# A change to a kernel

A Trainium2 kernel in Tile. Each change is traced through the code before it is run; then its result is given, and at the end why.

## The inputs

From the reference program:

~~~python
D_MODEL = 1024
BATCH = 1
SEQ = 256
DEPTH = 2
HEAD_DIM = 64
N_HEADS_A = D_MODEL // (2 * HEAD_DIM)
N_HEADS_B = D_MODEL // (2 * HEAD_DIM)
N_HEADS_C = D_MODEL // (2 * HEAD_DIM)
A_WIDTH = N_HEADS_A * HEAD_DIM
B_WIDTH = N_HEADS_B * HEAD_DIM
HYB_IN = 3 * A_WIDTH + 3 * B_WIDTH + N_HEADS_B
DIFF_QK = 2 * N_HEADS_C * HEAD_DIM
DIFF_V = N_HEADS_C * 2 * HEAD_DIM
D_FF = 2816
CONV_WIDTH = 3
ROPE_THETA = 10000.0
DILATED_PATTERNS = ((128, 1), (512, 4), (2048, 16))
BLOCK_Q = 128
NORM_EPS = 1e-6
SUBLN_EPS = 1e-5
N_EVEN = (DEPTH + 1) // 2
N_ODD = DEPTH // 2
CHUNK = 64
Q_BLOCK = 128
EPS = 1e-6
A_HEADS = 8
A_NOPE = 64
A_ROPE = 32
A_VDIM = 64
A_QLORA = 256
A_KVLORA = 128
B_HEADS = 4
B_DIM = 64
POOL_WINDOWS = (2, 4, 8, 16)
POOL_CH = 64
A_WIDTH_2 = A_HEADS * A_VDIM
B_WIDTH_2 = B_HEADS * B_DIM
C_WIDTH = len(POOL_WINDOWS) * POOL_CH
D_MIX = A_WIDTH_2 + B_WIDTH_2 + C_WIDTH
A_IN = A_QLORA + A_KVLORA + A_ROPE
B_IN = 3 * B_WIDTH_2
D_IN = A_IN + B_IN + C_WIDTH
def setup_inputs(seed=0):
    out = dict(first_inputs(seed))
    for name, value in second_inputs(seed + 1).items():
        if name != "x":
            out[name + "_2"] = value
    return out
def setup_inputs(seed=0):
    import zlib
    import numpy as np
    out = dict(_drawn_inputs(seed))
    spreads = {}
    factors = {'q_norm_g_2': 5.3,
     'kv_norm_g_2': 3.049,
     'final_g_2': 21.821,
     'pool_scale_2': 2.824,
     'b_group_2': 15.222}
    for name, (base, spread) in spreads.items():
        noise = np.random.default_rng([zlib.crc32(name.encode()), seed]).standard_normal(out[name].shape)
        drawn = base * np.exp(spread * noise) if base else spread * noise
        out[name] = __import__('jax').numpy.asarray(drawn.astype(out[name].dtype))
    for name, factor in factors.items():
        out[name] = (out[name] * factor).astype(out[name].dtype)
    return out
~~~

## The kernel

This version passes the check below. Parts that the changes do not touch are left out, as marked.

~~~python
import math
from contextlib import ExitStack, contextmanager, nullcontext
import numpy as np
import concourse.bass as bass
import concourse.tile as tile
from concourse import mybir
from concourse._compat import with_exitstack
F32 = mybir.dt.float32
F32R = mybir.dt.float32r
BF = mybir.dt.bfloat16
I32 = mybir.dt.int32
AF = mybir.ActivationFunctionType
OP = mybir.AluOpType
AX = mybir.AxisListType
PSUM = bass.MemoryType.PSUM
P = 128
S = 256
NT = 2
D = 1024
KD = D // P
# ... lines 21 to 34 stand in the diff
    def add(name, a, part=1):
        a = np.asarray(a, f).reshape(P, -1)
        offs[name] = (part, sum(c.shape[1] for c in cols[part]), a.shape[1])
        cols[part].append(a)
    i = np.arange(P)
    add("ident", np.eye(P), 0)
    def by_tile(t):
        return t.reshape(NT, P, -1).transpose(1, 0, 2)
    inv = (f(1.0) / (f(10000.0) ** (np.arange(0, 64, 2, dtype=f) / f(64)))).astype(f)
    ang = (np.arange(S, dtype=f)[:, None] * inv[None, :]).astype(f)
    cos, sin = np.cos(ang).astype(f), np.sin(ang).astype(f)
    cs = np.concatenate([cos, cos], 1)
    sn = np.concatenate([-sin, sin], 1)
# ... lines 48 to 51 left out
    qp, kp = np.arange(S)[:, None], np.arange(S)[None, :]
    dlt = qp - kp
    cnt = (dlt <= 128).astype(int) + (dlt % 4 == 0) + (dlt % 16 == 0)
    cnt = np.where(dlt >= 0, cnt, 0)
    lm = np.where(cnt > 0, np.log(np.maximum(cnt, 1)), NEG).astype(f)
    add("maskA", np.concatenate([lm[:P, :P], lm[P:, :]], 1))
    def diag(m):
        return np.concatenate([m, np.zeros((P, P)), m], 1)
    add("causal", diag(np.where(i[None, :] <= i[:, None], 0.0, NEG)))
    tri = (i[:, None] <= i[None, :]).astype(f)
    add("ntri", -np.concatenate([tri, np.ones((P, P), f)], 1))
    sel = np.zeros((P, 8), f)
# ... lines 64 to 66 left out
    inv = (f(10000.0) ** (-np.arange(0, 32, 2, dtype=f) / f(32))).astype(f)
    ang = (np.arange(S, dtype=f)[:, None] * inv[None, :]).astype(f)
    cos, sin = np.cos(ang).astype(f), np.sin(ang).astype(f)
    cs = np.concatenate([cos, cos], 1)
    sn = np.concatenate([-sin, sin], 1)
    sc = f(96.0 ** -0.5)
    add("ropeq", np.tile(np.concatenate([cs, -sn], 1).T * sc, (2, 1)), 2)
    add("cosk2", by_tile(cs), 2)
    add("sink2", by_tile(sn), 2)
    add("chunk", diag(np.where(i[None, :] // 64 <= i[:, None] // 64, 0.0, NEG)), 2)
    add("strictT", np.where(i[:, None] < i[None, :], 0.0, NEG), 4)
    add("below", i[:, None] < i[None, :], 4)
    add("nge", -(i[:, None] >= i[None, :]).astype(f), 2)
    pool = np.zeros((4, S, S), f)
    for g, w in enumerate((2, 4, 8, 16)):
        for t in range(S):
            lo = max(0, t - w + 1)
            pool[g, lo:t + 1, t] = f(1.0) / f(min(t + 1, w))
# ... lines 85 to 90 stand in the diff
_GAINS = ["ffn_norm", "norm1_g_2", "norm2_g_2", "final_norm", "q_norm_g_2", "kv_norm_g_2", "pool_scale_2", "diff_subln"]
def halves(qkT):
    return [(qkT[s, 0, :], qkT[s, 1, :]) for s in (slice(0, 64), slice(64, 128))]
class Net:
    def __init__(self, ctx, tc, a, out):
        self.tc, self.nc, self.a, self.out = tc, tc.nc, a, out
        nc = self.nc
        pool = lambda name, bufs=1, **kw: ctx.enter_context(tc.tile_pool(name=name, bufs=bufs, **kw))
        self.cp = pool("consts")
        self.acc = pool("acc", 4, space=PSUM)
        self.ps = pool("ps", 2, space=PSUM)
        self.sm = pool("small", 2)
        self.h = self.cp.tile([P, NT, D], F32, name="h")
# ... lines 104 to 107 left out
        for tt in range(NT):
# ... lines 109 to 112 left out
        self.mw, self.ready = [], []
        self.feed = lambda: None
    def load_gains(self, names, eng=None):
        nc = self.nc
        views = [self.a[n] if len(self.a[n].shape) > 1 else self.a[n].rearrange("(o n) -> o n", o=1) for n in names]
        m = sum(v.shape[0] * v.shape[1] // P for v in views)
        t = self.cp.tile([P, m], F32, name="gains%d" % len(names))
        with self.pool("rows") as pl:
            rows = pl.tile([m, P], F32, name="rows")
            c = 0
            for name, v in zip(names, views):
                n = v.shape[1] // P
                (eng or nc.sync).dma_start(rows[c:c + v.shape[0] * n], v.rearrange("l (k p) -> (l k) p", p=P))
                for l in range(v.shape[0]):
                    self.gains[name, l] = t[:, c:c + n]
                    c += n
            pt = self.ps.tile([P, m], F32, name="pb")
# ... lines 130 to 133 left out
    def load_const(self, part, pool, **kw):
        self.const[part] = pool.tile(list(_CONST[part].shape), F32, name="const%d" % part, **kw)
        self.nc.sync.dma_start(self.const[part], self.a["consts%d" % part])
    def c(self, name):
        part, o, n = _OFF[name]
        return self.const[part][:, o:o + n]
    def pool(self, name, bufs=1, side="left"):
        return self.tc.tile_pool(name=name, bufs=bufs, side=side, reuse_waits="tile")
# ... lines 142 to 157 left out
    def masks(self):
# ... lines 159 to 164 left out
        self.identb, self.onesb, self.none = mk("identb", BF), mk("onesb", BF), self.cp.tile([P, 1], F32, name="none")
# ... lines 166 to 183 left out
    def weights(self, srcs, shape, t=None):
        if t is None:
            t = self.wp.tile([P, 2048], F32, name="x")
        v = t[:, :int(np.prod(shape))].rearrange("p (a b) -> p a b", a=shape[0])
        c = 0
        for src in srcs:
            self.nc.sync.dma_start(v[:, :, c:c + src.shape[2]], src)
            c += src.shape[2]
        return v
# ... lines 193 to 197 left out
        for dst, of in parts or [(v, lambda t: t)]:
# ... lines 199 to 201 left out
    def split_w(self, srcs, shape, n=1, eng=None):
# ... lines 203 to 207 left out
        of = w.rearrange("p a b -> p (a b)")
# ... lines 209 to 249 left out
        for hf in range(2):
# ... lines 251 to 258 left out
    def prep_T(self, pool, g, bufs=2):
# ... lines 260 to 271 left out
    def big(self, pl, bufs=2):
# ... lines 273 to 278 left out
        ps = [self.acc.tile([P, 512], F32, name="acc") for _ in range(NT)]
# ... lines 280 to 300 left out
        ps = [[self.acc.tile([P, 512], F32, name="acc") for _ in range(2)] for _ in range(NT)]
# ... lines 302 to 316 left out
        for hf in range(2):
# ... lines 318 to 320 left out
    def rope(self, x, d, tt, kind, r):
        nc = self.nc
        _, nh, w = x.shape
# ... lines 324 to 336 left out
        pt = self.ps.tile([P, 2, S], F32, name="pb")
# ... lines 338 to 353 left out
        for tt, (c0, c1) in enumerate(((0, 128), (128, 384))):
# ... lines 355 to 363 left out
        for tt, (c0, c1) in enumerate(((0, 128), (128, 384))):
# ... lines 365 to 368 left out
        pt = self.ps.tile([P, 384], F32, name="pb")
# ... lines 370 to 374 left out
    def pv_pair(self, pTs, v, hi, lo):
        nc = self.nc
        po = self.ps.tile([P, S], F32, name="pb")
# ... lines 378 to 385 left out
    def hybrid(self):
        nc, a = self.nc, self.a
        w = a["hyb_w_in"][0]
        with self.pool("hyb") as pl:
# ... lines 390 to 393 left out
            first = self.proj_chunk(nT, w, [(0, 512)])
# ... lines 395 to 397 left out
            rs = self.stats()
# ... lines 399 to 405 left out
            sl = lambda hp: slice(hp * P, hp * P + P)
# ... lines 407 to 416 left out
            mask = self.c("maskA")
# ... lines 418 to 441 left out
            pc = self.ps.tile([P, S], F32, name="pb")
# ... lines 443 to 452 left out
            mask = self.c("causal")
# ... lines 454 to 469 left out
    def diff(self):
# ... lines 471 to 473 left out
        with self.pool("diff") as pl:
# ... lines 475 to 478 left out
            with self.behind():
                rs = self.stats()
# ... lines 481 to 495 left out
            mask = self.c("causal")
# ... lines 497 to 515 left out
    def diff_heads(self, pl, q, k, v, mask, nlam, gs, g, oT, finish):
        nc = self.nc
        o = pl.tile([P, NT, 2, P], F32, name="o", bufs=2)
        ps = []
# ... lines 520 to 532 left out
        for hh in range(2):
            c = slice(hh * P, hh * P + P)
            pT = self.probs_T(ps[hh])
            po = self.ps.tile([P, NT, P], F32, name="pb")
# ... lines 537 to 543 left out
        nc.vector.tensor_reduce(ss, sq, axis=AX.X, op=OP.add)
        r = self.rstd(ss.rearrange("p t h -> p (t h)"), P, 1e-5, "rsd")
        r = r.rearrange("p (t h) -> p t h", t=NT)
        for tt in range(NT):
            nc.vector.tensor_tensor(o[:, tt], o[:, tt], r[:, tt, :, None].to_broadcast([P, 2, P]), OP.mult)
        def finish():
            pt = self.ps.tile([P, 2, S], F32, name="pb")
# ... lines 551 to 556 left out
    def ffn(self, l):
        nc, a = self.nc, self.a
        wu, wd = a["ffn_w_up"][l], a["ffn_w_down"][l]
        NF = FF // P
        NG = NF // 2
        with self.pool("ffn", 2) as pl:
            cw = pl.tile([4 * NF, P], F32, name="cw", bufs=1)
# ... lines 564 to 567 left out
            with self.behind():
                rs = self.stats()
            rB = self.row_of(rs, pl)
            rB = rB.to_broadcast([P, 2, S])
            pt = self.ps.tile([P, 4 * NF], F32, name="pb")
            nc.tensor.transpose(pt, cw, self.ident[0:4 * NF, 0:4 * NF])
            cv = pl.tile([P, 4, NF], F32, name="cv", bufs=1)
            nc.vector.tensor_copy(cv.rearrange("p j f -> p (j f)"), pt)
            po = [[self.acc.tile([P, 512], F32, name="acc") for _ in range(2)] for _ in range(NT)]
            def up(g):
                with self.behind(nT_split) if g == 1 else nullcontext():
                    ws = [self.split_w([wu[:, o + g * 256:o + g * 256 + 256].rearrange("(k p) n -> p k n", p=P)],
                                       (KD, 256), 2 if g == 0 else 1, nc.gpsimd if g == 0 and o else None) for o in (0, FF)]
                pg = self.ps.tile([P, 2, S], F32, name="pa")
                pu = self.ps.tile([P, 2, S], F32, name="pb")
# ... lines 583 to 593 left out
                for f in range(2):
                    sc = lambda j: cv[:, j, 2 * g + f:2 * g + f + 1]
# ... lines 596 to 607 left out
            def down(g, hid):
                wh, wl = self.split_w([wd[g * 256:g * 256 + 256, :].rearrange("(k p) n -> p k n", p=P)], (2, D))
                for hf in range(2):
                    for tt in range(NT):
                        for f in range(2):
                            t = slice(tt * P, tt * P + P)
                            n = slice(hf * 512, hf * 512 + 512)
                            self.mm3(po[tt][hf], (hid[0][:, f, t], hid[1][:, f, t]), (wh[:, f, n], wl[:, f, n]),
                                     start=g == 0 and f == 0, stop=g == NG - 1 and f == 1)
            prev = None
            for g in range(NG):
                hid = up(g)
                if prev is not None:
# ... lines 621 to 623 left out
            self.residual(po)
    def mixer2(self, l):
        nc, a = self.nc, self.a
        w = a["w_in_2"][l]
        with self.pool("hring2", 2) as self.hp, self.pool("mixT") as pt, \
# ... lines 629 to 632 left out
            if l == 0:
                g1 = self.g01
            v = self.mw.pop(0)
            self.ready = [self.split(v[:, k:k + 2]) for k in (0, 2)]
            with self.behind() if l == 0 else nullcontext():
                nT = self.prep_T(pt, g1, 1)
                rs = self.stats()
            if l == 0:
                with self.tc.issue_after(self.lo.ins):
# ... lines 642 to 648 stand in the diff
                rs = r3
            rB = self.row_of(rs, pl)
            gq, gkv, gp = self.g("q_norm_g_2", l), self.g("kv_norm_g_2", l), self.g("pool_scale_2", l)
            pw = pl.tile([P, 2, P], F32, name="pw")
            nc.gpsimd.memset(pw, 0.0)
            for r in range(2):
                nc.scalar.dma_start(pw[r * 64:r * 64 + 64, :, r * 64:r * 64 + 64],
                                    a["pool_w_2"][l].rearrange("(g r) c d -> r c g d", r=2)[r])
            ps = self.proj_chunk(nT, w, [(0, 416)], 2)
            kr = pl.tile([P, NT, 2, 64], F32, name="kr")
            cn = pl.tile([P, NT, 384], F32, name="cn")
            for tt in range(NT):
                ss = self.sm.tile([P, 2], F32, name="ss2")
                for j, (c0, c1) in enumerate(((0, 256), (256, 384))):
                    nc.scalar.activation(cn[:, tt, c0:c1], ps[tt][:, c0:c1], AF.Square, scale=rs[:, tt:tt + 1],
                                         accum_out=ss[:, j:j + 1])
                r = self.rstd(ss, [256, 128], EPS, "rs2")
                for j, (c0, c1) in enumerate(((0, 256), (256, 384))):
                    nc.vector.tensor_scalar(cn[:, tt, c0:c1], ps[tt][:, c0:c1], rs[:, tt:tt + 1], r[:, j:j + 1],
                                            op0=OP.mult, op1=OP.mult)
                self.rope(ps[tt][:, None, 384:416], kr[:, tt, 0:1, 0:32], tt, "k2", rs[:, tt:tt + 1])
# ... lines 670 to 673 left out
            for j, scale in ((0, 0.125), (1, 1.0)):
                po = self.acc.tile([P, 2, S], F32, name="acc")
                wj = self.mw.pop(0)
                for hp in range(2):
                    wh, wl = self.split(wj[:, :, hp * P:hp * P + P])
                    for k in range(KD):
                        self.mm3(po[:, hp, :], (wh[:, k, :], wl[:, k, :]), (nT[0][:, k, :], nT[1][:, k, :]),
                                 start=k == 0, stop=k == KD - 1)
                self.feed()
                t = pl.tile([P, 2, S], F32, name="qkb%d" % j)
                nc.vector.scalar_tensor_tensor(t, po, scale, rB.to_broadcast([P, 2, S]), op0=OP.mult, op1=OP.mult)
                qkb.append(t)
            cT = pl.tile([P, 2, 3, S], F32R, name="cT")
            cT = [cT[:, j] for j in range(2)]
            pq = self.ps.tile([P, 2, S], F32, name="pb")
            pk = self.ps.tile([P, 2, S], F32, name="pb")
            for tt in range(NT):
                t = slice(tt * P, tt * P + P)
                for k in range(3):
                    nc.tensor.transpose(pq[:, k, t] if k < 2 else pk[:, 0, t], cn[:, tt, k * P:(k + 1) * P],
                                        self.ident)
                nc.tensor.transpose(pk[:, 1, t], kr[:, tt].rearrange("p a b -> p (a b)"), self.ident)
            for k in range(3):
                self.split_act(cT[0][:, k, :], cT[1][:, k, :], pq[:, k, :] if k < 2 else pk[:, 0, :],
# ... lines 698 to 709 left out
            for hp in range(4):
# ... lines 711 to 717 left out
                po = self.ps.tile([P, 2, S], F32, name="pa")
                for part in range(2):
                    for k in range(2):
                        c = 512 * k + 256 * part + P * (hp % 2)
                        x = [t[:, c:c + P] for t in uq]
                        self.mm3(po[:, part, :], x, (cT[0][:, k, :], cT[1][:, k, :]), start=k == 0, stop=k == 1)
                for s, r in ((lo, 0), (hi, 1)):
                    nc.scalar.activation(Q[s, hp, r, :], po[s, 0, :], AF.Copy, scale=96.0 ** -0.5)
                    nc.vector.tensor_tensor(Q[s, hp, 1 - r, :], po[s, 1, :], rope[s, :], OP.mult)
            v = pl.tile([P, NT, 512], F32, name="v2")
            wk = self.split(self.mw.pop(0), 1024, [
                (lambda t: t.rearrange("p (a h c) -> p a h c", a=2, h=8),
                 lambda t: t[:, 0].rearrange("p (h a c) -> p a h c", a=2, h=8))])
            self.feed()
            ck = [t[:, 2, :] for t in cT]
            for j in range(2):
                po = self.acc.tile([P, 2, S], F32, name="acc")
                for i in range(2):
                    h = 4 * j + 2 * i
                    self.mm3(po[:, i, :], [t[:, 64 * h:64 * h + P] for t in wk], ck, start=True, stop=True)
                nc.scalar.activation(K[lo, 2 * j:2 * j + 2, 0, :], po[lo], AF.Copy)
                nc.vector.tensor_copy(K[hi, 2 * j:2 * j + 2, 1, :], po[hi])
            for tt in range(NT):
                po = self.acc.tile([P, 512], F32, name="acc")
                self.mm3(po, [t[:, tt * P:tt * P + P] for t in ck], [t[:, 512:] for t in wk], start=True,
                         stop=True)
                nc.scalar.activation(v[:, tt, :], po, AF.Copy)
            mask = self.c("chunk")
            self.spool = self.acc
            latent = lambda hp: [self.probs(sc, mask) for sc in self.scores([(Q[:, hp, r], K[:, hp, r]) for r in range(2)])]
            first = latent(0), stick0
            vb, u = (pl.tile([P, NT, 256], F32, name=name) for name in ("vb2", "u2"))
            ps = self.proj_chunk(nT, w, [(928, 512)], 2)
            for tt in range(NT):
                nc.scalar.activation(vb[:, tt, :], ps[tt][:, 0:256], AF.Copy, scale=rs[:, tt:tt + 1])
                nc.scalar.activation(u[:, tt, :], ps[tt][:, 256:512], AF.Copy, scale=rs[:, tt:tt + 1])
            oT = self.big(pt, 1)
            for hp, stick in ((0, 0), (1, 1), (2, None), (3, None)):
                pTs = latent(hp) if hp else first[0]
                self.pv_pair(pTs, v[:, :, hp * P:hp * P + P], oT[0][:, hp, :], oT[1][:, hp, :])
                if stick is not None:
                    pTs = self.stick_pair(stick, qkb) if stick else first[1]
                    c = 4 + stick
                    self.pv_pair(pTs, vb[:, :, stick * P:stick * P + P], oT[0][:, c, :], oT[1][:, c, :])
            self.spool = None
            self.pooling(pl, pw, u, gp, oT)
            self.out_proj(oT, None, 1)
        self.feed = lambda: None
    def mixer_weights(self, l):
        a = self.a
        rows = lambda w, k0, k, c0, c1: w[k0 * P:(k0 + k) * P, c0:c1].rearrange("(k p) n -> p k n", p=P)
        w, wo = a["w_in_2"][l], a["w_out_2"][l]
        ws = ([rows(w, k0, 4, 0, 416) for k0 in (0, 4)] + [rows(w, 0, KD, c, c + 256) for c in (416, 672)] +
# ... lines 771 to 799 stand in the diff
        for tt in range(NT):
            nc.tensor.matmul(pr[:, tt * P:(tt + 1) * P], rs[:, tt:tt + 1].to_broadcast([P, P]), self.ident,
                             start=True, stop=True)
        rB = pool.tile([P, 1, S], F32, name="rB", bufs=1)
        nc.vector.tensor_copy(rB[:, 0, :], pr)
        return rB
    def stick_pair(self, hp, qkb):
        nc = self.nc
        below, nge = self.belowb, self.c("nge")
        pTs = []
        for r in range(2):
            s = slice(r * 64, r * 64 + 64)
# ... lines 812 to 816 left out
            e = self.wk.tile([P, 384], F32, name="p", bufs=4)
# ... lines 818 to 821 left out
            for c0 in (0, 256):
                nc.vector.tensor_tensor(e[:, c0:c0 + P], e[:, c0:c0 + P], below, OP.mult)
            nc.tensor.matmul(z, nge, e, start=False, stop=True, skip_group_check=True)
            nc.tensor.matmul(z[:, 128:256], self.none.to_broadcast([P, P]), e[:, 256:384], start=False, stop=True, skip_group_check=True)
            for c0 in (0, 256):
                nc.tensor.matmul(z[:, c0:c0 + P], self.identb, self.strictb, start=False, stop=True,
                                 skip_group_check=True)
            aT = self.wk.tile([P, 384], F32, name="pT", bufs=4)
            nc.scalar.activation(aT, z, AF.Exp)
            pTs.append(aT)
        return pTs
    def pooling(self, pl, pw, u, gp, oT):
        nc = self.nc
        self.load_const(3, pl, tag="cT")
        pm = self.c("pool").rearrange("p (g n) -> p g n", g=4)
        for hp in range(2):
            po = self.ps.tile([P, S], F32, name="pb")
            for r in range(2):
                g = 2 * hp + r
                nc.tensor.matmul(po[r * 64:r * 64 + 64, :], u[:, 0, g * 64:g * 64 + 64], pm[:, g, 0:256],
                                 start=True, stop=True)
            for r in range(2):
                g = 2 * hp + r
                nc.tensor.matmul(po[r * 64:r * 64 + 64, 128:256], u[:, 1, g * 64:g * 64 + 64], pm[:, g, 256:384],
                                 start=False, stop=True, skip_group_check=True)
            dT = self.wk.tile([P, 384], F32, name="dT", tag="p", bufs=4)[:, :S]
            nc.vector.tensor_copy(dT, po)
            py = self.ps.tile([P, S], F32, name="pb")
            nc.tensor.matmul(py, pw[:, hp, :], dT, start=True, stop=True)
            self.split_act(oT[0][:, 6 + hp, :], oT[1][:, 6 + hp, :], py, scale=gp[:, hp:hp + 1])
    def first_max(self, x, pl, name):
# ... lines 853 to 855 left out
        oh, m = t[:, :, 0:8], t[:, :, 8:10]
# ... lines 857 to 863 left out
    def load_router(self, l):
        nc, a = self.nc, self.a
        wr = self.c2.tile([P, KD, 36], F32, name="wr")
# ... lines 867 to 869 left out
        nc.sync.dma_start(br[:, 0:32], a["b_expert_2"][l:l + 1].to_broadcast([P, 32]))
        nc.sync.dma_start(br[:, 32:36], a["b_group_2"][l:l + 1].to_broadcast([P, 4]))
        gp = self.c2.tile([P, KD], F32, name="gp", bufs=2)
        nc.sync.dma_start(gp, a["norm2_g_2"][l].rearrange("(p k) -> p k", k=KD))
        nc.gpsimd.tensor_tensor(wr, wr, self.g("norm2_g_2", l)[:, :, None].to_broadcast([P, KD, 36]), OP.mult)
        self.router = wr, br, gp
    def moe(self, l):
        nc, tc, a = self.nc, self.tc, self.a
        with self.pool("xb", XB, side="right") as xb, self.pool("moeh") as ph, \
                self.pool("moe") as pl:
            self.free += [xb] * XB
            wr, br, gp = self.router
            lg = pl.tile([P, NT, 40], F32, name="lg", tag="lg")
            nc.gpsimd.memset(lg, NEG)
            hT = pl.tile([P, KD, S], F32, name="hT", tag="xg", bufs=2)
            for j in range(KD // 2):
                pt = self.ps.tile([P, 2, S], F32, name="pb")
# ... lines 887 to 890 left out
                if j % 2:
                    nc.vector.tensor_copy(hT[:, 2 * j:2 * j + 2, :], pt)
                else:
                    nc.scalar.activation(hT[:, 2 * j:2 * j + 2, :], pt, AF.Copy)
            pr = [self.ps.tile([P, 36], F32, name="pa") for _ in range(NT)]
            for k in range(KD):
                for tt in range(NT):
                    nc.tensor.matmul(pr[tt], hT[:, k, tt * P:tt * P + P], wr[:, k, :], start=k == 0, stop=k == KD - 1)
            rs = self.stats()
            for tt in range(NT):
                nc.vector.scalar_tensor_tensor(lg[:, tt, 0:36], pr[tt], rs[:, tt:tt + 1], br, op0=OP.mult, op1=OP.add)
            x = lg.rearrange("p t (r e) -> p (t r) e", e=8)
            oh1, m1 = self.first_max(x, pl, "m1")
            rest = pl.tile([P, NT * 5, 8], F32, name="rest", tag="rest")
            nc.vector.scalar_tensor_tensor(rest, oh1, NEG, x, op0=OP.mult, op1=OP.add)
            oh2, m2 = self.first_max(rest, pl, "m2")
            rows = lambda v: v.rearrange("p (t r) e -> p t r e", t=NT)
            grid = lambda v: v[:, :, :, None].to_broadcast([P, NT, 4, 8])
            one, two = rows(oh1)[:, :, 0:4, :], rows(oh2)[:, :, 0:4, :]
            ohg = rows(oh1)[:, :, 4, 0:4]
            both = pl.tile([P, NT, 4, 8], F32, name="both")
# ... lines 912 to 923 stand in the diff
                for tt in range(NT):
                    hv = self.h[:, tt, :].rearrange("p (q k) -> p k q", k=KD)
                    nc.scalar.activation(nh[:, tt], hv, AF.Copy)
                    nc.gpsimd.tensor_tensor(nl[:, tt], hv, nh[:, tt].bitcast(F32), OP.subtract)
            eg = pl.tile([P, NT, 4], F32, name="eg")
            mg = m1.rearrange("p (t r) -> p t r", t=NT)[:, :, 4:5]
            nc.vector.tensor_tensor(eg, lg[:, :, 32:36], mg.to_broadcast([P, NT, 4]), OP.subtract)
            nc.scalar.activation(eg, eg, AF.Exp)
            sv = pl.tile([P, 2, NT], F32, name="sv")
            nc.vector.tensor_reduce(sv[:, 0, :], eg, axis=AX.X, op=OP.add)
            nc.vector.reciprocal(sv[:, 1, :], sv[:, 0, :])
            nc.vector.tensor_tensor(sv[:, 1, :], sv[:, 1, :], rs, OP.mult)
            ew = pl.tile([P, 4, NT * 5], F32, name="ew")
            nc.vector.tensor_tensor(ew[:, 0], m2, m1, OP.subtract)
            nc.scalar.activation(ew[:, 1], ew[:, 0], AF.Exp)
            nc.vector.tensor_scalar(ew[:, 2], ew[:, 1], 1.0, None, op0=OP.add)
            nc.vector.reciprocal(ew[:, 3], ew[:, 2])
            w1, w2, p2 = (ew[:, j].rearrange("p (t r) -> p t r", t=NT)[:, :, 0:4] for j in (3, 0, 1))
# ... lines 942 to 976 stand in the diff
                self.residual(py)
    def most_tokens(self, pl, slot):
        nc = self.nc
        m = pl.tile([P, 1], F32, name="mt")
        nc.vector.tensor_reduce(m, slot, axis=AX.XY, op=OP.max)
        pt = self.ps.tile([1, P], F32, name="pb")
# ... lines 983 to 993 stand in the diff
        for k in range(KD):
            pt = self.ps.tile([P, S], F32, name="pb")
            for tt in range(NT):
                nc.tensor.transpose(pt[:, tt * P:(tt + 1) * P], xn[:, tt, k, :], self.ident)
            nc.vector.tensor_scalar(nT[:, k, :], pt, gp[:, k:k + 1], None, op0=OP.mult)
        wgd = a["w_gate_2"][l].rearrange("g e (p k) f -> p (g e) k f", k=KD)
        wud = a["w_up_2"][l].rearrange("g e (p k) f -> p (g e) k f", k=KD)
        wdd = a["w_down_2"][l].rearrange("g e (k p) n -> p (g e) k n", p=P)
        with tc.For_i(0, NE, 1) as e:
            ce = pl.tile([P, NT], F32, name="ce")
            nc.vector.tensor_copy(ce, co[:, :, bass.ds(e, 1)])
            gu = [self.ps.tile([P, 2, 256], F32, name="pa") for _ in range(NT)]
            for k in range(KD):
                w = pl.tile([P, 2, 256], F32, name="wo", tag="yh", bufs=2)
                nc.sync.dma_start(w[:, 0], wgd[:, bass.ds(e, 1), k])
                nc.sync.dma_start(w[:, 1], wud[:, bass.ds(e, 1), k])
                for tt in range(NT):
                    nc.tensor.matmul(gu[tt], nT[:, k, tt * P:tt * P + P], w, start=k == 0, stop=k == KD - 1)
            hT = []
            for tt in range(NT):
                hid = pl.tile([P, 256], F32, name="hid", bufs=2)
                nc.scalar.activation(hid, gu[tt][:, 0, :], AF.Silu, scale=rs[:, tt:tt + 1])
                nc.vector.scalar_tensor_tensor(hid, hid, ce[:, tt:tt + 1], gu[tt][:, 1, :], op0=OP.mult, op1=OP.mult)
                hT.append([self.hid_T(pl, hid[:, f * P:f * P + P]) for f in range(2)])
            for hf in range(2):
                n = slice(hf * 512, hf * 512 + 512)
                pd = [self.ps.tile([P, 512], F32, name="pa") for _ in range(NT)]
                for f in range(2):
                    w = pl.tile([P, 512], F32, name="wo", tag="yh", bufs=2)
                    nc.sync.dma_start(w, wdd[:, bass.ds(e, 1), f, n])
                    for tt in range(NT):
                        nc.tensor.matmul(pd[tt], hT[tt][f], w, start=f == 0, stop=f == 1)
                for tt in range(NT):
                    nc.vector.tensor_tensor(self.h[:, tt, n], self.h[:, tt, n], pd[tt], OP.add)
    def hid_T(self, pl, hid):
        nc = self.nc
        pt = self.ps.tile([P, P], F32, name="pb")
        nc.tensor.transpose(pt, hid, self.ident)
# ... lines 1032 to 1047 stand in the diff
                        nc.tensor.matmul(pg[:, k, :], x[:, tt, k0 + k, :], oh[:, tt], start=tt == 0 and j == 0,
                                         stop=tt == 1 and j == 1)
            nc.scalar.activation(xg[:, k0, :], pg[:, 0, :], AF.Copy, scale=gp[:, k0:k0 + 1])
            nc.vector.tensor_scalar(xg[:, k0 + 1, :], pg[:, 1, :], gp[:, k0 + 1:k0 + 2], None, op0=OP.mult)
        return oh, xg
# ... lines 1053 to 1095 stand in the diff
            fs = slice(f * P, f * P + P)
            hid = pl.tile([P, P], F32, name="hid", bufs=2)
            self.silu = nc.scalar.activation(hid, gu[:, 0, fs], AF.Silu, scale=cw[:, 1:2])
            nc.vector.scalar_tensor_tensor(hid, hid, cw[:, 0:1], gu[:, 1, fs], op0=OP.mult, op1=OP.mult)
            hT.append(self.hid_T(pl, hid))
        scatter(1)
        ys = []
# ... lines 1103 to 1120 stand in the diff
        self.exp_table()
        with self.pool("fin") as pl:
            gB = self.gB
            ss = self.squares()
            xn = pl.tile([P, NT, D], F32, name="xn")
            for eng, n in ((nc.gpsimd, slice(0, 512)), (nc.vector, slice(512, D))):
                for tt in range(NT):
                    eng.tensor_tensor(xn[:, tt, n], self.h[:, tt, n], gB[:, n], OP.mult)
            rs = self.rstd(ss, D, EPS, "rs")
            y = pl.tile([P, NT, D], F32, name="y")
            nc.vector.tensor_scalar(y[:, 0], xn[:, 0], rs[:, 0:1], None, op0=OP.mult)
            nc.scalar.activation(y[:, 1], xn[:, 1], AF.Copy, scale=rs[:, 1:2])
# ... lines 1133 to 1136 left out
def tile_net(ctx, tc, a, out):
    k = Net(ctx, tc, a, out)
    one = [k.hybrid, lambda: k.ffn(0), k.diff, lambda: k.ffn(1)]
    two = [lambda: k.mixer2(0), lambda: k.moe(0), lambda: k.mixer2(1), lambda: k.moe(1), k.final_norm]
    for block, stages, base in ((k.block1, one, 0), (k.block2, two, 4)):
        with block():
            for i, s in enumerate(stages):
# ... lines 1144 to 1146 left out
        for tt in range(NT):
            k.nc.sync.dma_start(out[0, tt * P:(tt + 1) * P, :], k.h[:, tt])
_INS = ["x", "attn_norm", "ffn_norm", "final_norm", "hyb_w_in", "hyb_b_f", "hyb_w_out", "diff_w_qkv",
# ... lines 1150 to 1152 left out
        "w_down_2", "final_g_2"]
def kernel(**inputs):
# ... lines 1155 to 1158 left out
    inputs = dict(inputs, **{f"consts{i}": c for i, c in enumerate(_CONST)})
    for name in _INS + [*(f"consts{i}" for i in range(len(_CONST)))]:
        v = np.ascontiguousarray(inputs[name])
        arrays[f"in_{name}_dram"] = v
        args[name] = nc.dram_tensor(f"in_{name}_dram", v.shape, mybir.dt.from_np(v.dtype),
                                    kind="ExternalInput").ap()
    out = nc.dram_tensor("out_0_dram", (1, S, D), F32, kind="ExternalOutput").ap()
# ... lines 1166 to 1169 left out
~~~

## The check

Each version is built for the chip and then run in the instruction-level simulator with its race detector on. The run must end, and the outputs must be finite and agree with the reference within bounds. A version can fail by a data race, a semaphore race, a deadlock, NaN or inf, wrong values, a read of memory that it has not written, or a refusal by the build. The simulator fills memory that was never written with NaN and refuses most reads of bytes that still belong to an earlier tile. Tile gives a tile its slot at its first write; tiles of one tag take their slots in the order in which the code first writes them, while other ready work may be reordered; a deadlock over slots is found when the kernel is built.

## Change 1, to the kernel above

~~~diff
--- before.py
+++ after.py
@@ -21,14 +21,15 @@
 FF = 2816
 NEG = -1e30
 EPS = 1e-6
-CAP = 64
-LIMIT = CAP
-XH = 7
-XA = 8
-XB = 4
+CAP = 32
+XH = 2
+XA = 3
+XB = 1
 SCRATCH = 1024
 BIG = 3e38
 NE = 32
+NP = 11
+XW = 6144
 def _const_table():
     f = np.float32
     cols, offs = ([], [], [], [], []), {}
@@ -85,6 +86,8 @@
             pool[g, t, t] -= f(1.0)
     add("pool", np.concatenate([pool[:, :P, :], pool[:, P:, P:]], 2).transpose(1, 0, 2), 3)
     add("slots", np.tile(np.arange(1, CAP + 1), (P, 1)), 2)
+    add("quad", i[:, None] // CAP == np.arange(4)[None, :], 2)
+    add("third", np.tile(np.arange(3), (P, NP)), 2)
     add("down8", np.tile(8.0 - np.arange(8), (P, 1)), 2)
     return [np.concatenate(c, 1) for c in cols], offs
 _CONST, _OFF = _const_table()
@@ -642,7 +645,6 @@
                     for tt in range(NT):
                         nc.vector.scalar_tensor_tensor(self.h[:, tt, :], self.h[:, tt, :], rs[:, tt:tt + 1], self.gB,
                                                        op0=OP.mult, op1=OP.mult)
-                self.feed()
                 r2 = self.stats()
                 r3 = self.sm.tile([P, NT], F32, name="r3")
                 nc.vector.tensor_tensor(r3, rs, r2, OP.mult)
@@ -771,29 +773,34 @@
               [rows(a["w_uq_2"][l], 0, 2, 0, 768)] + [rows(a["w_ukv_2"][l], 0, 1, 0, 1024)] +
               [rows(w, k0, 4, 928, 1440) for k0 in (0, 4)] + [rows(wo, k0, 2, 0, D) for k0 in range(0, KD, 2)])
         self.mw = []
-        for j, v in enumerate(ws):
-            if l == 0 and j == 2:
-                self.gB = self.row_gains("final_norm")
-            self.mw.append(self.weights([v], v.shape[1:], self.place()))
-        free = XH + XA - len(ws) - (l == 0)
+        for j in range(0, len(ws), 3):
+            t, c = self.place(), 0
+            for v in ws[j:j + 3]:
+                n = v.shape[1] * v.shape[2]
+                self.mw.append(self.weights([v], v.shape[1:], t[:, c:c + n]))
+                c += n
+                if l == 0 and len(self.mw) == 4:
+                    self.gB = self.row_gains("final_norm", t[:, XW - D:XW])
+        free = XH + XA - len(ws) // 3
         self.prefetch(l, 0, free)
-        fed = iter(range(free, XH + XA))
+        fed = iter(range(1, len(ws) + 1))
+        more = iter(range(free, XH + XA))
         def feed():
-            self.done(1)
-            for n in [next(fed, None)]:
-                if n is not None:
-                    self.piece(l, n)
+            if next(fed) % 3 == 0:
+                self.done(1)
+                for n in [next(more, None)]:
+                    if n is not None:
+                        self.piece(l, n)
         self.feed = feed
     def place(self):
         self.taken.append(self.free.pop(0))
-        return self.taken[-1].tile([P, 2048], F32, name="x")
+        return self.taken[-1].tile([P, XW], F32, name="x")
     def done(self, n):
         self.free += self.taken[:n]
         del self.taken[:n]
-    def row_gains(self, name):
-        t = self.place()
-        self.nc.sync.dma_start(t[:, 0:D], self.a[name].rearrange("(o n) -> o n", o=1).to_broadcast([P, D]))
-        return t[:, 0:D]
+    def row_gains(self, name, t):
+        self.nc.sync.dma_start(t, self.a[name].rearrange("(o n) -> o n", o=1).to_broadcast([P, D]))
+        return t
     def row_of(self, rs, pool):
         nc = self.nc
         pr = self.ps.tile([P, S], F32, name="pb")
@@ -912,12 +919,40 @@
             nc.vector.tensor_tensor(both, one, two, OP.add)
             mask = pl.tile([P, NT, NE], BF, name="mask")
             nc.vector.tensor_tensor(mask.rearrange("p t (r e) -> p t r e", r=4), both, grid(ohg), OP.mult)
-            pk = self.ps.tile([P, NT, NE], F32, name="pb")
+            pk = self.ps.tile([P, 3, NE], F32, name="pb")
             nc.tensor.matmul(pk[:, 0, :], self.belowb, mask[:, 0, :], start=True, stop=True)
             nc.tensor.matmul(pk[:, 1, :], self.onesb, mask[:, 0, :], start=True, stop=False)
             nc.tensor.matmul(pk[:, 1, :], self.belowb, mask[:, 1, :], start=False, stop=True)
-            slot = pl.tile([P, NT, NE], F32, name="slot")
-            nc.vector.scalar_tensor_tensor(slot, pk, 1.0, mask, op0=OP.add, op1=OP.mult)
+            nc.tensor.matmul(pk[:, 2, :], self.onesb, mask[:, 0, :], start=True, stop=False)
+            nc.tensor.matmul(pk[:, 2, :], self.onesb, mask[:, 1, :], start=False, stop=True)
+            slot, over, v, u = (pl.tile([P, NT, 3 * NP], F32, name=name) for name in ("slot", "over", "second", "u"))
+            nc.gpsimd.memset(slot[:, :, NE:], 0.0)
+            nc.vector.scalar_tensor_tensor(slot[:, :, 0:NE], pk[:, 0:2], 1.0, mask, op0=OP.add, op1=OP.mult)
+            thirds = lambda t: t.rearrange("p t (j r) -> p t j r", r=3)
+            eq = pl.tile([P, NP, 3], F32, name="eq")
+            nc.gpsimd.memset(eq[:, NP - 1], 1.0)
+            c3 = pl.tile([P, 2, NP - 1, 3], F32, name="c3")
+            third = self.c("third").rearrange("p (j r) -> p j r", r=3)
+            nc.vector.scalar_tensor_tensor(c3[:, 0], third[:, 0:NP - 1], -0.25,
+                                           pk[:, 2, 0:NE - 2].rearrange("p (j r) -> p j r", r=3), op0=OP.mult, op1=OP.add)
+            top = pl.tile([P, 2, NP - 1], F32, name="top")
+            nc.vector.tensor_reduce(top[:, 0], c3[:, 0], axis=AX.X, op=OP.max)
+            nc.vector.tensor_tensor(eq[:, 0:NP - 1], c3[:, 0], top[:, 0, :, None].to_broadcast([P, NP - 1, 3]),
+                                    OP.is_equal)
+            eqB = eq[:, None].to_broadcast([P, NT, NP, 3])
+            nc.vector.tensor_scalar(over, slot, -float(CAP), 0.0, op0=OP.add, op1=OP.max)
+            nc.vector.tensor_tensor(thirds(v), thirds(over), eqB, OP.mult)
+            s4 = pl.tile([P, NT, NP, 4], F32, name="s4")
+            def by_pass(dst, first, second):
+                nc.gpsimd.tensor_copy(dst[:, :, :, 1:4], thirds(first))
+                nc.vector.tensor_reduce(dst[:, :, 0:NP - 1, 0], thirds(second)[:, :, 0:NP - 1], axis=AX.X, op=OP.add)
+                nc.vector.tensor_copy(dst[:, :, NP - 1, 0:4:3], second[:, :, NE - 2:NE])
+            by_pass(s4, slot, v)
+            nc.vector.tensor_tensor(c3[:, 1], eq[:, 0:NP - 1], third[:, 0:NP - 1], OP.mult)
+            nc.vector.tensor_reduce(top[:, 1], c3[:, 1], axis=AX.X, op=OP.add)
+            most = pl.tile([1, NP - 1], I32, name="most")
+            nc.vector.tensor_copy(most, top[0:1, 1])
+            _, most = nc.values_load_multi_w_load_instructions(most, engines=[mybir.EngineType.PE], min_val=0, max_val=2)
             nh = ph.tile([P, NT, KD, P], F32R, name="nh")
             nl = ph.tile([P, NT, KD, P], F32R, name="nl")
             with tc.issue_after(self.exp.ins):
@@ -942,35 +977,40 @@
             nc.vector.tensor_tensor(w1, w1, ohg, OP.mult)
             nc.vector.tensor_tensor(w1, w1, sv[:, 1, :, None].to_broadcast([P, NT, 4]), OP.mult)
             nc.vector.tensor_tensor(w2, w1, p2, OP.mult)
-            comb = pl.tile([P, NT, NE], F32, name="comb", tag="lg")
-            cv = comb.rearrange("p t (r e) -> p t r e", r=4)
+            comb = pl.tile([P, NT, 3 * NP], F32, name="comb", tag="lg")
+            nc.gpsimd.memset(comb[:, :, NE:], 0.0)
+            cv = comb[:, :, 0:NE].rearrange("p t (r e) -> p t r e", r=4)
             nc.vector.tensor_tensor(cv, one, grid(w1), OP.mult)
             nc.vector.tensor_tensor(both, two, grid(w2), OP.mult)
             nc.vector.tensor_tensor(cv, cv, both, OP.add)
-            idc = pl.tile([P, NT, 194], F32R, name="idc")
+            nc.vector.tensor_tensor(u, over, v, OP.subtract)
+            nc.vector.scalar_tensor_tensor(u, v, -float(CAP), u, op0=OP.add, op1=OP.max)
+            c4 = pl.tile([P, NT, NP, 4], F32, name="c4")
+            nc.vector.tensor_tensor(thirds(v), thirds(comb), eqB, OP.mult)
+            by_pass(c4, comb, v)
+            idc = pl.tile([P, NT, P + 8 * NP + 2], F32R, name="idc")
             for tt in range(NT):
                 nc.gpsimd.tensor_copy(idc[:, tt, 0:P], self.ident)
-            for src, c0, c1 in ((comb, P, 160), (rs[:, :, None], 192, 193)):
-                n = c1 - c0
-                nc.gpsimd.tensor_copy(idc[:, :, c0:c1], src)
-                nc.gpsimd.tensor_tensor(idc[:, :, c1:c1 + n], src, idc[:, :, c0:c1].bitcast(F32), OP.subtract)
+            for src, c0, n in ((c4.rearrange("p t j c -> p t (j c)"), P, 4 * NP), (rs[:, :, None], P + 8 * NP, 1)):
+                nc.gpsimd.tensor_copy(idc[:, :, c0:c0 + n], src)
+                nc.gpsimd.tensor_tensor(idc[:, :, c0 + n:c0 + 2 * n], src, idc[:, :, c0:c0 + n].bitcast(F32), OP.subtract)
             py = [[self.acc.tile([P, 512], F32, name="acc") for _ in range(2)] for _ in range(NT)]
             scatter = lambda hf: None
-            for pair in range(NE // 2):
-                if pair % 2 == 0:
-                    oh, xg = self.gather(pl, slot, 2 * pair, nh, nl, gp)
-                scatter = self.expert_pair(pl, l, pair, oh, xg, idc, py, scatter)
-                if pair == 4 and l == 0:
+            for j in range(NP):
+                if j % 2 == 0:
+                    oh, xg = self.gather(pl, s4, j, nh, nl, gp)
+                scatter = self.expert_pass(pl, l, j, oh, xg, idc, py, most[j] if j < NP - 1 else None, scatter)
+                if j == 3 and l == 0:
                     self.load_router(1)
-                if pair == 3:
-                    self.prefetch(l, 0, 6 * (pair + 1) + XH + XA + XB)
-                    with tc.If(self.most_tokens(pl, slot) > LIMIT):
-                        self.overflow(pl, l, slot, comb, rs, nh, nl, gp)
+                if j == 2:
+                    self.prefetch(l, 0, 3 * (j + 1) + XH + XA + XB)
+                    with tc.If(self.most_tokens(pl, u) > 0):
+                        self.overflow(pl, l, u, comb, rs, nh, nl, gp)
             self.free = [place for place in self.free if place is not xb]
             if l == 0:
                 self.mixer_weights(1)
             else:
-                self.gB = self.row_gains("final_g_2")
+                self.gB = self.row_gains("final_g_2", self.place()[:, 0:D])
             scatter(0)
             scatter(1)
             with tc.issue_after(self.lo.ins):
@@ -983,11 +1023,11 @@
         nc.tensor.transpose(pt, m, self.ident)
         mi = pl.tile([1, 1], I32, name="mi")
         nc.vector.tensor_reduce(mi, pt, axis=AX.X, op=OP.max)
-        return nc.values_load(mi, min_val=0, max_val=S)
-    def overflow(self, pl, l, slot, comb, rs, nh, nl, gp):
+        return nc.values_load(mi, min_val=-S, max_val=S)
+    def overflow(self, pl, l, u, comb, rs, nh, nl, gp):
         nc, tc, a = self.nc, self.tc, self.a
-        co = pl.tile([P, NT, NE], F32, name="co", tag="rest")
-        nc.vector.scalar_tensor_tensor(co, slot, float(LIMIT), comb, op0=OP.is_gt, op1=OP.mult)
+        co = pl.tile([P, NT, 3 * NP], F32, name="co", tag="rest")
+        nc.vector.scalar_tensor_tensor(co, u, 0.0, comb, op0=OP.is_gt, op1=OP.mult)
         nT = pl.tile([P, KD, S], F32, name="n2To", tag="xg", bufs=2)
         xn = pl.tile([P, NT, KD, P], F32, name="xno", tag="xg", bufs=2)
         nc.vector.tensor_tensor(xn, nh.bitcast(F32), nl.bitcast(F32), OP.add)
@@ -1032,16 +1072,18 @@
         t = pl.tile([P, P], F32, name="hidT", bufs=4)
         nc.vector.tensor_copy(t, pt)
         return t
-    def gather(self, pl, slot, e0, nh, nl, gp):
-        nc = self.nc
-        oh = pl.tile([P, NT, 4 * CAP], F32R, name="oh", bufs=2)
-        xg = pl.tile([P, KD, 4 * CAP], F32, name="xg", tag="xg", bufs=2)
-        sl = self.c("slots")[:, None, :].to_broadcast([P, 4, CAP])
+    def gather(self, pl, s4, j0, nh, nl, gp):
+        nc = self.nc
+        m = min(2, NP - j0)
+        oh = pl.tile([P, NT, m * P], F32R, name="oh", bufs=2)
+        xg = pl.tile([P, KD, m * P], F32, name="xg", tag="xg", bufs=2)
+        sl = self.c("slots")[:, None, :].to_broadcast([P, 4 * m, CAP])
         for tt in range(NT):
-            nc.vector.tensor_tensor(oh[:, tt].rearrange("p (e s) -> p e s", e=4), sl,
-                                    slot[:, tt, e0:e0 + 4, None].to_broadcast([P, 4, CAP]), OP.is_equal)
+            row = s4[:, tt, j0:j0 + m].rearrange("p j c -> p (j c)")
+            nc.vector.tensor_tensor(oh[:, tt].rearrange("p (e s) -> p e s", s=CAP), sl,
+                                    row[:, :, None].to_broadcast([P, 4 * m, CAP]), OP.is_equal)
         for k0 in range(0, KD, 2):
-            pg = self.ps.tile([P, 2, 4 * CAP], F32, name="pb")
+            pg = self.ps.tile([P, 2, m * P], F32, name="pb")
             for k in range(2):
                 for j, x in enumerate((nh, nl)):
                     for tt in range(NT):
@@ -1053,43 +1095,52 @@
     def piece(self, l, n):
         if (l, n) not in self.pieces:
             nc, a = self.nc, self.a
-            pair, j = divmod(n, 6)
-            g, e = divmod(2 * pair + (j // 2 if j < 4 else j - 4), 8)
-            t = self.place()
-            if j < 4:
-                v = t.rearrange("p (a k f) -> p a k f", a=2, f=256)
+            j, part = divmod(n, 3)
+            e = slice(3 * j, min(3 * j + 3, NE))
+            m = e.stop - e.start
+            t = self.place()[:, 0:2048 * m]
+            if part < 2:
+                v = t.rearrange("p (e a n) -> p e a n", e=m, a=2)
                 for i, w in enumerate(("w_gate_2", "w_up_2")):
-                    src = a[w][l, g, e].rearrange("(p k) f -> p k f", k=KD)
-                    nc.sync.dma_start(v[:, i], src[:, (j % 2) * 4:(j % 2) * 4 + 4])
+                    src = a[w][l].rearrange("g e (p k) f -> p (g e) (k f)", k=KD)
+                    nc.sync.dma_start(v[:, :, i], src[:, e, part * 1024:part * 1024 + 1024])
+                v = t.rearrange("p (e a k f) -> p e a k f", e=m, a=2, f=256)
             else:
-                v = t.rearrange("p (k n) -> p k n", k=2)
-                nc.sync.dma_start(v, a["w_down_2"][l, g, e].rearrange("(k p) n -> p k n", p=P))
+                v = t.rearrange("p (e k n) -> p e k n", e=m, k=2)
+                src = a["w_down_2"][l].rearrange("g e (k p) n -> p (g e) k n", p=P)
+                for i in range(2):
+                    nc.sync.dma_start(v[:, :, i], src[:, e, i])
             self.pieces[l, n] = v
         return self.pieces[l, n]
     def prefetch(self, l, n0, n1):
         for n in range(n0, n1):
             self.piece(l, n)
-    def expert_pair(self, pl, l, pair, oh, xg, idc, py, scatter):
-        nc = self.nc
-        w = [self.piece(l, 6 * pair + j) for j in range(6)]
-        wg, wd = (w[0:2], w[2:4]), w[4:6]
-        c0 = (pair % 2) * 2 * CAP
-        po = self.ps.tile([P, NT, 194], F32, name="pb")
+    def expert_pass(self, pl, l, j, oh, xg, idc, py, most, scatter):
+        nc = self.nc
+        w = [self.piece(l, 3 * j + i) for i in range(3)]
+        of = (0, 0, 1, 1) if most is None else (None, 0, 1, 2)
+        pick = lambda t, c: t[:, of[c]] if of[c] is not None else t[:, bass.ds(most, 1)]
+        c0 = (j % 2) * P
+        po = self.ps.tile([P, NT, P + 8 * NP + 2], F32, name="pb")
         for tt in range(NT):
             nc.tensor.matmul(po[:, tt, :], oh[:, tt, c0:c0 + P], idc[:, tt, :], start=True, stop=True)
         ohT = pl.tile([P, NT, P], F32R, name="ohT", bufs=2)
         nc.scalar.activation(ohT, po[:, :, 0:P], AF.Copy)
         cw = pl.tile([P, 2], F32, name="cw", bufs=3)
-        for r in range(2):
-            s = slice(r * CAP, r * CAP + CAP)
-            nc.vector.tensor_reduce(cw[s, 0:1], po[s, :, P + 2 * pair + r:192:32], axis=AX.XY, op=OP.add)
-        nc.vector.tensor_reduce(cw[:, 1:2], po[:, :, 192:194], axis=AX.XY, op=OP.add)
+        cq = pl.tile([P, NT, 2, 4], F32, name="cq", bufs=2)
+        for tt in range(NT):
+            row = po[:, tt, P:P + 8 * NP].rearrange("p (w j c) -> p w j c", w=2, j=NP)[:, :, j, :]
+            nc.vector.tensor_tensor(cq[:, tt], row, self.c("quad")[:, None, :].to_broadcast([P, 2, 4]), OP.mult)
+        nc.vector.tensor_reduce(cw[:, 0:1], cq.rearrange("p t w c -> p (t w c)"), axis=AX.X, op=OP.add)
+        nc.vector.tensor_reduce(cw[:, 1:2], po[:, :, P + 8 * NP:], axis=AX.XY, op=OP.add)
         gu = self.ps.tile([P, 2, 256], F32, name="pa")
+        quarter = lambda c: slice(c * CAP, c * CAP + CAP)
         for k in range(KD):
-            for r in range(2):
-                s = slice(r * CAP, r * CAP + CAP)
-                nc.tensor.matmul(gu[s], xg[:, k, c0 + r * CAP:c0 + r * CAP + CAP], wg[r][k // 4][:, :, k % 4, :],
-                                 start=k == 0, stop=k == KD - 1)
+            for c in range(4):
+                s = quarter(c)
+                x = pick(w[k // 4], c)
+                x = x[:, :, k % 4, :] if of[c] is not None else x[:, 0, :, k % 4, :]
+                nc.tensor.matmul(gu[s], xg[:, k, c0 + s.start:c0 + s.stop], x, start=k == 0, stop=k == KD - 1)
         scatter(0)
         hT = []
         for f in range(2):
@@ -1103,18 +1154,19 @@
         for hf in range(2):
             pd = self.ps.tile([P, 512], F32, name="pa")
             for f in range(2):
-                for r in range(2):
-                    s = slice(r * CAP, r * CAP + CAP)
-                    nc.tensor.matmul(pd[s], hT[f][:, s], wd[r][:, f, hf * 512:hf * 512 + 512],
-                                     start=f == 0, stop=f == 1)
+                for c in range(4):
+                    s = quarter(c)
+                    x = pick(w[2], c)
+                    x = x[:, f] if of[c] is not None else x[:, 0, f]
+                    nc.tensor.matmul(pd[s], hT[f][:, s], x[:, hf * 512:hf * 512 + 512], start=f == 0, stop=f == 1)
             ys.append([pl.tile([P, 512], F32R, name="y" + x, bufs=2) for x in "hl"])
             self.split_act(*ys[hf], pd)
-        self.done(6)
+        self.done(3)
         def scatter(hf):
             for tt in range(NT):
-                for j, y in enumerate(ys[hf]):
-                    nc.tensor.matmul(py[tt][hf], ohT[:, tt, :], y, start=pair == 0 and j == 0,
-                                     stop=pair == NE // 2 - 1 and j == 1)
+                for i, y in enumerate(ys[hf]):
+                    nc.tensor.matmul(py[tt][hf], ohT[:, tt, :], y, start=j == 0 and i == 0,
+                                     stop=j == NP - 1 and i == 1)
         return scatter
     def final_norm(self):
         nc = self.nc
~~~

### Trace

1. Hunks in order.
   - Constants: CAP 32, XH/XA/XB = 2/3/1, NP = 11, XW = 6144; consts "quad" and "third".
   - `mixer2` loses one `self.feed()`.
   - `mixer_weights` packs three weights per place; `feed` acts every third call; `place` gives 24576-byte tiles; `row_gains` takes a view.
   - `moe`: `pk` gains a third row; new `over`, `v`, `u`, `eq`, `c3`, `top`, `s4`, `most` and PE registers.
   - `c4`; `idc` has 218 columns; there are 11 passes; the overflow `If` moves to `j == 2`.
   - `most_tokens`/`overflow` use `u`; `gather` covers two passes; `piece` holds three experts; `expert_pass` uses four 32-row quarters; scatter bounds change.

2. Does the ring memory grow? Before: 19 × 8192 = 155648 bytes. After: 6 × 24576 = 147456 bytes. In the mixer, 15 × 8192 = 5 × 24576 = 122880. The new small tiles take roughly 2 to 3 KiB, less than the 8192 saved. Closed.

3. Packed mixer weights: sizes are 1664, 1664, 2048 | 2048, 1536, 1024 | 2048 × 3 | 2048 × 3. Sums are 5376, 4608, 6144, 6144. `gB` goes to 5120:6144 of the second place, beyond 4608. No overlap.

4. Are there more than 12 feeds, which would make `next(fed)` raise? The old l = 0 path freed 12 weights plus `gB` and had one extra feed, the removed one; l = 1 freed 12. The printed lines agree with 12, although some feed calls are left out. Feed 3 releases weights 0..2, feed 6 releases 3..5 with `gB` (already read), feed 9 releases 6..8, feed 12 the last. Pieces 0..4 then hold five places.

5. Second-chance slots. For a count of 40, slot = 35 gives over = 3. If that expert wins `eq`, v = 3 and column 0 of its pass matches 3. The offsets 0, -0.25, -0.5 break ties among integer counts. In `pk`, the third group opens with start after the other two closed, so cleared bits lose no data. `u = max(v-32, over-v)`: a winner has u > 0 only above slot 64, a loser above 32, so the remaining tokens go to `overflow`.

6. Last pass, j = 10: `by_pass` puts slots 30 and 31 in columns 1 and 2, and `dst[:, :, NP - 1, 0:4:3]` puts their second chances in 0 and 3. `of = (0, 0, 1, 1)` matches. Column 3 is written by gpsimd and then by vector, a tracked WAW pair. `slot[:, :, NE:]` and the comb column are memset before the reads.

7. `po` is 2 × 218 × 4 = 1744 bytes, within a 2 KiB bank. The copies into `idc` cover 0:128, 128:172, 172:216, 216 and 217, so every column is written. `cq` picks quarter c with `quad`. The four `gu[s]` outputs start at partitions 0, 32, 64, 96: distinct quadrants, whose bits the Trainium skill's PSUM page describes as cleared per bank and quadrant. No interference.

8. Pieces: part 0 takes k = 0..3 as 1024 columns, part 1 k = 4..7, and part 2 the down weights. The dynamic `t[:, bass.ds(most, 1)]` followed by `x[:, 0, :, k % 4, :]` has shape [128, 2, 256]. After pass 2 all six places are free; `prefetch` up to 3·3+6 = 15 places pieces 9..14, exactly six.

9. Tag "xg" has `bufs=2`. First writes in order: `hT`, the gather at j = 0 (call it G0), the gather at j = 2 (G2), then whatever follows. G0 serves passes 0 and 1. `c0 = (j % 2) * P` shows that G2 serves passes 2 and 3.

10. What is live when the `If` arrives? `if j == 2:` runs after `expert_pass` for j = 2. Pass 3 has not been written yet, and it reads G2 through `xg[:, k, c0 + s.start:c0 + s.stop]` with c0 = 128. The old code ran `overflow` after pair 3, the second user of its gather, so both xg tiles were finished there.

11. What does `overflow` take? `nT = pl.tile(... tag="xg", bufs=2)` and `xn = pl.tile(... tag="xg", bufs=2)`. The first write of `xn` takes G0's slot. `nc.vector.tensor_scalar(nT[:, k, :], pt, ...)` must take the other slot while `xn` is still being transposed. That slot is G2's, and it is released only after pass 3's `gu` matmuls.

12. Could pass 3's matmuls be scheduled before the `If` and so release G2? They write `gu = self.ps.tile(..., name="pa")`. Inside `overflow`, `gu` and `pd` are also "pa" tiles and stand earlier in the code; tiles of one tag are first written in code order. Overflow's `pa` tiles are written only after reading `nT`. Pass 3's `po` is likewise a "pb" tile standing behind overflow's `pt` tiles. So pass 3 waits on overflow, and overflow waits on pass 3.

13. Does the same reasoning wrongly condemn the old code through tag "yh"? There, `wo` uses both "yh" slots while pair 3's pending scatter still reads its `yh` tiles. Those scatter matmuls write `py`, already allocated, and read only finished tiles, so they need no new slot and can be placed ahead of the `If`. The old order had an escape. The G2 readers need new PSUM slots of a blocked tag and have none.

14. Does it matter whether the branch is taken? No: slots inside the `If` are given when the kernel is built, whatever `u` holds at run time.

15. Weighing: arithmetic, layouts, ring accounting and bank use hold on the printed lines. The move from an odd pair to even pass 2 leaves G2 live across a block that needs both xg slots. This cycle exists on every schedule and is met while building, before any value is computed. The forecast is a slot deadlock: `nT` waits for G2, G2 for pass 3's `gu`, and that for overflow's "pa" tiles.

Verdict before the run: it deadlocks (chance of passing: 5 in 100).

### Result

The version deadlocked.

~~~text
DeadlockException: Deadlock detected!
Tile oh_8133 (needed by I-8135, InstTensorTensor from kernel.py::1083) is waiting for a slot of tag 'oh' (without tag= or offset=, a tile's tag is its name) of pool 'moe' (bufs=2); all of that tag's slots are held by oh_7464, oh_7892.
Tile xno_7655 (needed by I-7651, BassTileConditionalBlock from kernel.py::1007) is waiting for a slot of tag 'xg' of pool 'moe' (bufs=2); only 1 of that tag's slots is held (by xg_7465), but this control-flow block can't start until as many are free as its body uses.
Tile x_8032 (needed by I-8033, InstDMACopy from kernel.py::1106) is waiting for a slot of tag 'x' (without tag= or offset=, a tile's tag is its name) of pool 'xa' (bufs=3); all of that tag's slots are held by x_7613, x_7616, x_7622.
Tile x_8038 (needed by I-8039, InstDMACopy from kernel.py::1112) is waiting for a slot of tag 'x' (without tag= or offset=, a tile's tag is its name) of pool 'xb' (bufs=1); all of that tag's slots are held by x_7619.
Tile x_8184 (needed by I-8185, InstDMACopy from kernel.py::1106) is waiting for a slot of tag 'x' (without tag= or offset=, a tile's tag is its name) of pool 'xh' (bufs=2); all of that tag's slots are held by x_7625, x_7628.
If the tiles on a line above must be live at the same time, raise bufs= for their tag or give some of them another tag.
  line 1218, in kernel: with tile.TileContext(nc) as tc:
~~~

## Trying a fix

Steps 9 to 12 found it. The message's `xno_7655` is `xn` in `overflow`; `xg_7465` is G2, kept for pass 3. The conditional block needs both `xg` slots at its start. The guard `if j == 2:` must move to an odd pass; 3 keeps the old index.

~~~diff
--- before.py
+++ after.py
@@ -1003,5 +1003,5 @@
                 if j == 3 and l == 0:
                     self.load_router(1)
-                if j == 2:
+                if j == 3:
                     self.prefetch(l, 0, 3 * (j + 1) + XH + XA + XB)
                     with tc.If(self.most_tokens(pl, u) > 0):
~~~

After pass 3 both gathers have had their last reader, and the gather for passes 4 and 5 stands behind the block. The prefetch then ends at 12 + 6 = 18, so pieces 12 to 17 fill exactly six free places. The pending scatter still needs no new slot. `load_router(1)` now precedes the block, but `gp` has two buffers. Held PE registers or a value fault could have been hidden by the deadlock; these are the main remaining risk. Chance of passing: 82 in 100.

The patched version passed the check.

The run confirms that the build now orders the whole program and that its values hold; it was not run on a chip. The patch cures the fault for the check and keeps the change. Pieces 12 to 14 now stand behind pass 3's code instead of ahead of it, and `load_router(1)` moves before the block. The cause's "must move to an odd pass" is too strong: after the last pass, 10, which is even, no gather has a reader left either, and a third `xg` buffer would leave the block its two slots, if SBUF has room for it.

## Why change 1 failed

The deciding rule is in the message: a conditional block starts only when as many slots of a tag are free as its body uses. The check's rule on first writes closes the cycle, since pass 3's `po` and `gu` stand behind the body's tiles of tags `pb` and `pa`. Before the change the block came after pair 3, the second and last user of its gather, so both `xg` slots could be free there.

On a chip. The build stops while the instructions are being ordered, so no program exists and nothing reaches a chip.

The trace in hindsight. Steps 10 to 12 decided it. Step 11 is false in mechanism: "The first write of `xn` takes G0's slot". The message shows one slot held and the other free; the block takes neither until two are free. Step 15 repeats this with "`nT` waits for G2". The recounted numbers hold: 147456 bytes, 1744 bytes, 218 columns, 15 pieces, 12 weights. Step 4 rested partly on left-out feed calls; the patched version's pass settles that, and also bears out steps 5 to 8 for what the simulator executed. Whether the check's inputs take the overflow branch is not shown, so the values that the branch computes may be untested. Step 13's `yh` escape fits the passing order.

To carry over. When a change regroups loop trips around a conditional block, list the tiles still to be read after the block and check that each tag its body uses has all the needed slots free at that point. Where a slot is still held, check whether its remaining readers can be placed ahead of the block; they cannot if they need first writes of tags that the body also uses and writes earlier in the code.
